# A change to a kernel

A Trainium2 kernel in raw Bass. Each change is traced through the code before it is run; then its result is given, and at the end why.

## The inputs

From the reference program:

~~~python
D_MODEL = 1024
BATCH = 1
SEQ = 512
DEPTH = 2
N_MIXERS = 2
EPS = 1e-6
NEG_INF = -1e30
HG_HEADS = 8
HG_DK = 128
HG_DV = D_MODEL // HG_HEADS
HG_CHUNK = 64
NSA_HEADS = 16
NSA_KV = 4
NSA_GROUP = NSA_HEADS // NSA_KV
NSA_HD = D_MODEL // NSA_HEADS
CMP_LEN = 32
CMP_STRIDE = 16
SEL_LEN = 64
SEL_TOPK = 16
WINDOW = 512
Q_BLOCK = 32
FORCED_SCORE = 1e4
D_FF = 2816
CONV_W = 3
DEPTH_2 = 1
D_MIX = D_MODEL
ATT_WIDTH = D_MIX // 2
POOL_WIDTH = D_MIX - ATT_WIDTH
HEAD_DIM = 64
N_HEADS = ATT_WIDTH // HEAD_DIM
IDX_HEADS = 4
IDX_DIM = 64
IDX_ROPE_DIM = 32
INDEX_TOPK = 256
POOL_WINDOWS = (2, 4, 8, 16)
N_POOL_GROUPS = len(POOL_WINDOWS)
POOL_CH = POOL_WIDTH // N_POOL_GROUPS
ROPE_THETA = 10000.0
NORM_EPS = 1e-6
Q_BLOCK_2 = 128
IN_SPLITS = (ATT_WIDTH, ATT_WIDTH, ATT_WIDTH, IDX_HEADS * IDX_DIM, IDX_DIM, IDX_HEADS, POOL_WIDTH)
IN_COLS = sum(IN_SPLITS)
_drawn_inputs = setup_inputs
def setup_inputs(seed=0):
    out = dict(first_inputs(seed))
    for name, value in second_inputs(seed + 1).items():
        if name != "x":
            out[name + "_2"] = value
    return out
def setup_inputs(seed=0):
    import zlib
    import numpy as np
    out = dict(_drawn_inputs(seed))
    spreads = {}
    factors = {'norm_mix': 4.153,
     'norm_ffn': 4.608,
     'hg_gnorm': 6.855,
     'nsa_cmp_pe': 4.018,
     'ffn_conv_b': 6.146,
     'ffn1_norm_2': 4.722,
     'mix_norm_2': 4.058,
     'q_norm_2': 8.0,
     'k_norm_2': 8.0,
     'ffn2_norm_2': 7.487,
     'pool_scale_2': 2.713}
    for name, (base, spread) in spreads.items():
        noise = np.random.default_rng([zlib.crc32(name.encode()), seed]).standard_normal(out[name].shape)
        drawn = base * np.exp(spread * noise) if base else spread * noise
        out[name] = __import__('jax').numpy.asarray(drawn.astype(out[name].dtype))
    for name, factor in factors.items():
        out[name] = (out[name] * factor).astype(out[name].dtype)
    return out
~~~

## The kernel

This version passes the check below. Parts that the changes do not touch are left out, as marked.

~~~python
import numpy as np
import concourse.bass as bass
import concourse.mybir as mybir
F32 = mybir.dt.float32
F32R = mybir.dt.float32r
I32 = mybir.dt.int32
ALU = mybir.AluOpType
ACT = mybir.ActivationFunctionType
AX = mybir.AxisListType
P = 128
S = 512
D = 1024
KD = D // P
TT = S // P
FF = 2816
KF = FF // P
EPS = 1e-6
NEG = -1e30
RAW = 4
SPL = 2
FIRST = 5
UP_GROUPS = KF // 2
# ... lines 23 to 26 left out
    cols, at = [], {}
    def put(name, a):
        a = np.asarray(a, np.float32).reshape(P, -1)
        at[name] = (sum(c.shape[1] for c in cols), a.shape[1])
# ... lines 31 to 54 left out
class Signal:
    def __init__(self, nc, name, table, found):
        self.sem, self.name, self.n = nc.alloc_semaphore(name), name, 0
        self.table, self.found = table, found
    def up(self, key, by=1):
# ... lines 60 to 62 left out
        return self.sem, by
    def more(self, key, by=16):
        self.n += by
        self.found[self.name, key] = self.n
        return self.sem, by
    def at(self, key):
        if not self.table:
            return self.sem, 1
        return self.sem, self.table[self.name, key]
class Lane:
    def __init__(self, e):
        self.e, self.passed = e, {}
    def wait_ge(self, sem, value):
        if self.passed.get(sem.name, 0) < value:
            self.e.wait_ge(sem, value)
            self.passed[sem.name] = value
SIGNALS = """
unit_multiplied vec_turned x_turned x_squares_summed mod_summed feature_sum
hg_scores hg_turned hg_states_in hg_out head_sum
dsa_scores dsa_turned dsa_out heads_turned
nsa_scores nsa_turned nsa_pair nsa_out pe_turned c_hidden c_value c_scores_by_key c_scores c_turned gates_turned index_heads index_scores pool_mixed out_turned
nsa_exp nsa_kept_act c_gate c_key_high c_kept c_exp c_probs
w_high small_act x_in h_high squared rstd act_evac hg_placed_act hg_turned_kept
head_rstd dsa_exp dsa_kept_act query_high heads_high index_kept relu
w_low mod_unit_added mod_ready small_vec vec_copied x_new scaled h_low dve_evac hg_placed hg_query hg_state head_scaled
nsa_max nsa_rec nsa_kept_vec pe_kept gates_kept c_hidden_bias c_hidden_out c_key_low c_value_kept c_zero_vec c_add c_max c_fac
dsa_max dsa_rec dsa_kept_vec head_summed
heads_low index_acc topk_max topk_out masked rotated_v tables_v pool_corrected pooled out_copied x_by_token x_by_token_kept
hid_conv hid_gated hid_low
squares_added
nsa_bias nsa_scaled key_twice c_zero c_bias c_less c_scaled
w_low_pool dsa_scaled
hg_key hg_total gated_g rotated_q rotated_k pool_step
silu hid_high
mod_rows mod_rows_kept squares_by_vector final_step hid_scaled pool_mean
first_copied up_part pool_sum feature_made
""".split()
class Kernel:
    def __init__(self, nc, io, const_at, table):
        self.nc, self.io, self.const_at = nc, io, const_at
        self.found = {}
        sem = lambda name: Signal(nc, name, table, self.found)
# ... lines 105 to 111 stand in the diff
        self.phase_landed = sem("phase_landed")
        self.pe, self.act, self.dve, self.pool, self.sp = (Lane(e) for e in (nc.tensor, nc.scalar, nc.vector, nc.gpsimd, nc.sync))
        self.vec_at, self.vec_rows = self.vectors()
        self.memory()
        self.plan()
    def __getitem__(self, name):
        return self.sig[name]
    def sb(self, name, shape, dt=F32, at=None):
        size = int(np.prod(shape[1:])) * 4
        if at is None:
            at = self.free
            self.free += (size + LINE - 1) // LINE * LINE
        assert at + size <= self.nc.sbuf_usable_end, (name, at + size)
        return self.nc.alloc_sbuf_tensor_at(name, shape, dt, offset=at)
    def memory(self):
        nc, sb = self.nc, self.sb
        self.free = (nc.sbuf_base + LINE - 1) // LINE * LINE
        self.const = sb("const", [P, self.const_at["ones"][0] + P])
        self.xT = sb("xT", [P, KD, S])
        self.h_at = self.free
        self.h_hi, self.h_lo = sb("h_hi", [P, KD, S], F32R), sb("h_lo", [P, KD, S], F32R)
        self.w_raw = [sb(f"w_raw{i}", [P, 1024]) for i in range(RAW)]
        self.w_hi = [sb(f"w_hi{i}", [P, 1024], F32R) for i in range(SPL)]
        self.w_lo = [sb(f"w_lo{i}", [P, 1024], F32R) for i in range(SPL)]
        self.m_at = self.free
        self.m_raw = [sb(f"m_raw{i}", [P, 1024]) for i in range(2)]
        self.m_acc = sb("m_acc", [P, 5, 1024])
# ... lines 139 to 142 left out
        self.ps = nc.alloc_psum_tensor("ps", [P, 8, S], F32)
        self.eps, self.lb, self.oml = self.small[:, 0:1], self.small[:, 8:16], self.small[:, 16:24]
        self.mod_rows = sb("mod_rows", [P, 1024], at=self.h_at)
        self.first = [self.m_raw[0][:, :], self.m_raw[1][:, :]] + [self.m_acc[:, k, :] for k in (2, 3, 4)]
# ... lines 147 to 152 left out
        at = ar + 81920 + 5 * 512
# ... lines 154 to 156 left out
        self.decay_at = {1: (wide[0], 0), 2: (wide[1], 0), 3: (self.m_acc[:, 4, :], 0), 4: (self.m_acc[:, 4, :], 512),
                         5: (self.m_acc[:, 4, :], 768), 6: (self.m_acc[:, 4, :], 896), 7: (self.m_acc[:, 4, :], 960)}
# ... lines 159 to 170 left out
        at = [self.m_at]
# ... lines 172 to 221 left out
        self.w_raw += [sb(f"w_raw{RAW + j}", [P, 1024], at=ar + 77824 + 4096 * j if j < 4 else m + 20480 + 4096 * (j - 4)) for j in range(MORE_RAW)]
# ... lines 223 to 228 left out
        for tag, base, sq in (("first", ar + 18432, None), ("hg", ar, None), ("ffn_a", ar, ar + 2 * KF * 2048), ("nsa", ar, None)):
# ... lines 230 to 250 left out
    def vectors(self):
        io, at, used = self.io, {}, [0] * 4
# ... lines 253 to 259 left out
        for name in ("norm_mix", "norm_ffn", "final_norm", "ffn1_norm_2", "mix_norm_2", "ffn2_norm_2"):
# ... lines 261 to 268 left out
    def plan(self):
        io, self.unit = self.io, {}
        self.units, self.loads, self.load_at, self.slot, self.slot_before, self.raw_before = [], [], {}, [], [], []
        raw_held, split_held, turn = {}, {}, {"raw": 0, "split": 0}
        self.blocks = {}
        self.mod_b = self.v["ada_b"].rearrange("p (l a k) -> p l a k", l=2, a=6)
        def load(key, pieces, slot=None):
            if slot is None:
                slot, turn["raw"] = turn["raw"], (turn["raw"] + 1) % RAW
# ... lines 278 to 281 left out
        def unit(width, fast=None, slots=SPL):
            u, slot = len(self.units), turn["split"] % slots
            turn["split"] = (slot + 1) % slots
# ... lines 285 to 303 left out
        def ffn(tag, gate_w, up_w, down_w):
            for g in range(PLAIN_GROUPS if tag in FAST else UP_GROUPS):
                pieces = both(gate_w, up_w, 2 * g)
                group((tag, g), lambda u, pieces=pieces: pieces(pairs_of(tag)[u]))
            if tag in FAST:
                for g in range(PLAIN_GROUPS, UP_GROUPS):
# ... lines 310 to 316 left out
            for half in halves_of(tag):
                for pair in range(UP_GROUPS):
                    one([(kk, slice(0, 512), down_w[(2 * pair + kk) * P:(2 * pair + kk + 1) * P, half * 512:half * 512 + 512])
# ... lines 320 to 326 left out
        ffn("ffn_a", io["ffn_w_up"][0][:, 0:FF], io["ffn_w_up"][0][:, FF:2 * FF], io["ffn_w_down"][0])
# ... lines 328 to 339 left out
        for gi, (_, c0, width) in enumerate(DSA_GROUPS):
            group(("dsa", gi), k_tiles(w, slice(c0, c0 + width)), width)
        for gi in HALVES:
            pieces = k_tiles(io["w_out_2"][0], slice(gi * 512, gi * 512 + 512))
            group(("dsa_out", gi), lambda u, pieces=pieces: pieces(OUT_PAIRS["dsa"][u]))
        ffn("ffn_d", io["ffn2_w_gate_2"][0], io["ffn2_w_up_2"][0], io["ffn2_w_down_2"][0])
    def raw_slot(self, u):
        fast = self.units[u][1]
        if fast is None:
            return self.loads[self.load_at[u]][1]
        return fast_slot(fast[1], WEIGHTS_IN.get(fast[2], PRODUCTS[fast[2]][0]))
    def raw(self, u):
        return self.w_raw[self.raw_slot(u)]
    def hi(self, u):
        return self.w_hi[self.slot[u]]
    def lo(self, u):
        return self.w_lo[self.slot[u]]
    def moving(self, feature, kt):
        if feature.startswith("t"):
            return self.feat[feature][:, kt, 0, :], self.feat[feature][:, kt, 1, :]
        kt, tok = kt + 4 * (feature[1] == "2"), slice(256 * (feature[2] == "2"), 256 * (feature[2] == "2") + 256)
        return self.h_hi[:, kt, tok], self.h_lo[:, kt, tok]
    def cb_of(self, tag, j):
        return self.gate_buf[:, j, :] if tag in FAST else self.cb[j][:, :]
    def half(self, t, width):
# ... lines 365 to 379 stand in the diff
HALVES = (1, 0)
PLAIN = {"ffn_b": "ffn_c", "ffn_c": "dsa_in", "dsa": "ffn_d"}
PLAIN_BEFORE = {h_tag: tag for tag, h_tag in PLAIN.items()}
PLAIN_SUMS = {"ffn_b": ("ffn_b", "final"), "ffn_c": ("ffn_c",), "dsa": ("dsa",)}
FAST = ("ffn_a", "ffn_b", "ffn_c", "ffn_d")
PLAIN_GROUPS = 2
MORE_RAW = 6
FAST_SPL = 3
PRODUCTS = {"p5": ("s1", "t1", "Y"), "p1": ("a11", "b11", "X"), "p7": ("s3", "t3", "Z"), "p6": ("s2", "t2", "W"),
            "p2": ("a12", "b21", "X"), "p4": ("a22", "t4", "Z"), "p3": ("s4", "b22", "Y")}
OPENING = ("p5", "p1", "p7", "p6")
WEIGHTS_IN = {"p5": "chain", "p6": "chain", "p3": "chain", "p7": "third"}
OPENS_WITH = {"chain": "a21", "third": "a11"}
LAST_READ = {"chain": "p3", "third": "p7", "a11": "p1", "a12": "p2", "a22": "p4"}
ADDED = {"p6": "a11", "p3": "a12"}
def fast_order():
    return [(g, p) for g in range(PLAIN_GROUPS, UP_GROUPS) for p in PRODUCTS]
def fast_slot(g, name):
    return ("chain", "third", "a11", "a12", "a22").index(name) + (0 if g % 2 else 5)
def sum_signal(g, name):
    return 2 * (g % 2) + (name == "third")
def fast_bank(tag, g, role):
    return up_banks(tag, g)["XYZW".index(role)]
def halves_of(tag):
    return (0, 1) if tag in ("ffn_c", "ffn_d") else HALVES
# ... lines 405 to 407 left out
    first = 4 * ((g + (tag in ("ffn_c", "ffn_d"))) % 2)
    return range(first, first + 4)
OUT_PAIRS = {"hg": (0, 1, 2, 3), "nsa": (0, 1, 2, 3), "dsa": (2, 3, 0, 1)}
# ... lines 411 to 416 left out
def norm_order(tag):
    return list(range(KD)) if tag == "first" else [4 * half + n for half in halves_of(tag) for n in range(4)]
# ... lines 419 to 431 left out
def sync_program(K):
    nc, sp = K.nc, K.sp
    def weights(n):
        key, slot, pieces = K.loads[n]
        raw_free(K, sp, key, K.raw_before[n])
        for kk, cols, src in pieces:
            two = K.w_raw[slot][:, :].rearrange("p (kk c) -> p kk c", kk=4 if type(key) is tuple else 2)
# ... lines 439 to 444 left out
                    nc.sync.dma_start(K.rows[first:first + n, tile, :], src).then_inc(*K.rows_landed.more("all"))
        if u >= FIRST:
            sp.wait_ge(*K["mod_ready"].at(("first", u - FIRST)))
        nc.sync.dma_start(K.first[u % FIRST], K.io["ada_w"][0, u % KD * P:(u % KD + 1) * P, u // KD * D:(u // KD + 1) * D]) \
            .then_inc(*K.first_landed[u % FIRST].up(u, 16))
        if u == 2 * KD - 4:
            weights(0)
    for n in range(1, len(K.loads)):
        weights(n)
    out = K.io["out"].rearrange("b (t p) d -> p (b t) d", p=P)
    for half in halves_of("ffn_d"):
        for t in range(TT):
            cols = slice(half * 512, half * 512 + 512)
            sp.wait_ge(*K["out_copied"].at((t, half)))
            nc.sync.dma_start(out[:, t:t + 1, cols], K.out_tok[:, t:t + 1, cols]).then_inc(*K.out_stored.more("all"))
    sp.wait_ge(*K.out_stored.at("all"))
def tensor_program(K):
    tensor_start(K)
    tensor_hgrn_in(K)
    tensor_hgrn_mix(K)
    tensor_out_proj(K, "hg")
    tensor_norm_rest(K, "hg", 6)
    K.pe.wait_ge(*K["x_new"].at(("hg", 7)))
    K.pe.wait_ge(*K["mod_unit_added"].at((1, 0, KD - 1)))
    tensor_mod_columns(K, (1, 0), 0, 5)
# ... lines 470 to 480 stand in the diff
    tensor_stay_busy(K, 7, 7)
    tensor_ffn(K, "ffn_b")
    tensor_ffn(K, "ffn_c")
    tensor_dsa_in(K)
    tensor_dsa_mix(K)
    tensor_ffn(K, "ffn_d")
def tensor_stay_busy(K, count, bank):
    for _ in range(count):
        K.nc.tensor.matmul(K.ps[:, bank, 0:256], K.ones, K.const[:, :], start=True, stop=True)
def tensor_start(K):
    nc, pe = K.nc, K.pe
    def turn_rows(tile):
        n = K.vec_rows[tile]
        nc.tensor.transpose(K.ps[:, 4 + tile, 0:n], K.rows[0:n, tile, :], K.ident[0:n, 0:n]) \
            .then_inc(*K["vec_turned"].up(tile))
    pe.wait_ge(*K.first_rows_landed.at("all"))
    turn_rows(0)
    pe.wait_ge(*K.x_landed.at("all"))
    for kt in range(KD):
        if kt >= 4:
            pe.wait_ge(*K["x_in"].at(kt - 4))
        for t in range(TT):
            ins = nc.tensor.transpose(K.ps[:, kt % 4, t * P:(t + 1) * P], K.xin[:, t, kt * P:(kt + 1) * P], K.ident)
        ins.then_inc(*K["x_turned"].up(kt))
    pe.wait_ge(*K.rows_landed.at("all"))
# ... lines 506 to 508 left out
    tensor_norm_rest(K, "first", 0)
    pe.wait_ge(*K["vec_copied"].at(3))
    for part in range(2):
        pe.wait_ge(*K["mod_ready"].at(("first", 8 * part + 7)))
        tensor_mod_columns(K, (0, part), part, 4 + part)
        tensor_stay_busy(K, 12 if part == 0 else 5, 7)
def tensor_mod_columns(K, part, slot, bank):
    for n in range(KD):
        ins = K.nc.tensor.matmul(K.ps[:, bank, n:n + 1], K.m_acc[:, slot, n * P:(n + 1) * P], K.ones[:, 0:1], start=True, stop=True)
    ins.then_inc(*K["mod_summed"].up(part))
def tensor_mod_rows(K, layer, bank):
    K.pe.wait_ge(*K["mod_unit_added"].at((0, 5, KD - 1)))
    for half in range(2):
        for slot in range(4):
            ins = K.nc.tensor.matmul(K.ps[32 * slot:32 * slot + 32, bank + half, :], K.ones[:, 0:32],
                                     K.m_acc[:, slot, half * 512:half * 512 + 512], start=True, stop=True)
# ... lines 525 to 530 left out
def tensor_square_sum(K, tag, kt):
    sq, order = K.scratch[tag][0], norm_order(tag)
# ... lines 533 to 540 left out
def tensor_norm_rest(K, tag, first):
    for kt in norm_order(tag)[first:]:
        tensor_square_sum(K, tag, kt)
def tensor_plain_sum(K, tag):
    for n, s in enumerate(PLAIN_SUMS[tag]):
        bank, total = (4 if tag == "ffn_c" else 0) + n, K.plain_sum[s]
        K.pe.wait_ge(*K["squares_by_vector"].at((s, 7)))
        K.pe.wait_ge(*K["x_new"].at((tag, norm_order(tag)[5])))
# ... lines 549 to 553 left out
def tensor_unit_products(K, tag, u, items, done=None, midway=None):
    n = 0
    for at, (out, lhsT, rhs, start, stop) in enumerate(items):
# ... lines 557 to 569 left out
def feature_items(K, u, banks, moving=None, count=KD, by_bank=False, first=0):
# ... lines 571 to 579 left out
def token_items(K, u, banks, width, by_bank=False, features=None, count=KD):
# ... lines 581 to 590 left out
def hid_items(K, u, n, banks, by_token, by_bank=False):
    items, pair = [], n % UP_GROUPS
    hi, lo, hid_hi, hid_lo = K.hi(u), K.lo(u), K.ring_hi[n % 2], K.ring_lo[n % 2]
    order = [(kk, t) for kk in range(2) for t in range(4)]
    for kk, t in sorted(order, key=lambda o: o[1]) if by_bank else order:
        out, opens, ends = K.ps[:, banks[t], :], pair == kk == 0, pair == UP_GROUPS - 1 and kk == 1
# ... lines 597 to 605 left out
def tensor_first_unit(K, h_tag, u0, banks, width=None):
# ... lines 607 to 625 left out
def tensor_group(K, h_tag, u0, banks, width=None, beside=None, tag=None, midway=None, first=False):
# ... lines 627 to 635 left out
        at = (u0 + u, pairs[u])
# ... lines 637 to 663 left out
def tensor_hgrn_mix(K):
# ... lines 665 to 687 left out
    def turn(h):
# ... lines 689 to 745 left out
    for i in range(KD + 5):
        if i < KD:
            scores(6, i)
        for after, fn in ((2, turn), (3, carry), (5, square_sum), (4, output)):
# ... lines 750 to 758 left out
def decay(K, m, h, heads):
    n = S >> m
    tile, at = K.decay_at[m] if m else (K.proj[:, 8:16, :].rearrange("p h t -> p (h t)"), 0)
    return tile[:, at + h * n:at + (h + heads) * n]
def ends(d, a):
    return d.rearrange("p (n a t) -> p n a t", a=2, t=1)[:, :, a, :]
def made_with(h, level):
    return (h | 1 if level <= 5 else h), level
def placed(K, n):
    return K["hg_placed_act"].at(n) if n >= level_number(5, 0) else K["hg_placed"].at(n | 1)
def tensor_out_proj(K, tag):
    pe = K.pe
    pe.wait_ge(*K["mod_ready"].at("mod05"))
    for i, gi in enumerate(HALVES):
        pe.wait_ge(*(K["head_scaled"].at(KD - 1) if i else K["head_rstd"].at((KD - 1, "ln"))))
        for u in range(4):
            tensor_out_unit(K, tag, i, u)
def tensor_out_unit(K, tag, i, u):
    gi, pair = HALVES[i], OUT_PAIRS[tag][u]
    at = K.unit[tag + "_out", gi] + u
    K.pe.wait_ge(*K["h_low"].at((tag + "_out", 2 * pair + 1)))
    K.pe.wait_ge(*w_low(K, at))
    def done(n):
        if i and n and tag not in PLAIN:
            tensor_square_sum(K, tag, norm_order(tag)[n + 2])
# ... lines 784 to 789 stand in the diff
    def beside(u):
        if u == 2:
            tensor_plain_sum(K, before)
    def emptied(g):
        if tag in FAST and g >= PLAIN_GROUPS:
            for role in "WZYX":
                pe.wait_ge(*fast_freed(K, tag, g, role))
        elif before:
            pe.wait_ge(*K["hid_scaled"].at((tag, g, 3)))
        else:
            pe.wait_ge(*K["hid_gated"].at((tag, g, 1)))
            pe.wait_ge(*K["hid_conv"].at((tag, g, 1, 2)))
    for g in range(PLAIN_GROUPS if tag in FAST else UP_GROUPS):
        if g < 2:
            tensor_ffn_banks(K, tag, g)
        else:
            emptied(g - 2)
        tensor_group(K, tag, K.unit[tag, g], up_banks(tag, g), beside=beside if before and g == 0 else None,
                     first=g == 0 and not before)
    if tag in FAST:
        tensor_fast_up(K, tag, emptied)
    for h, half in enumerate(halves_of(tag)):
        banks = range(4 * half, 4 * half + 4)
        emptied(UP_GROUPS - 2 + h)
        if tag in MOD_AMID and h:
            pe.wait_ge(*K["mod_ready"].at("mod1%d" % MOD_AMID[tag][0]))
        for pair in range(UP_GROUPS):
            u, final = K.unit[tag, "down"] + h * UP_GROUPS + pair, pair == UP_GROUPS - 1
            pe.wait_ge(*K["hid_low"].at((tag, h * UP_GROUPS + pair) if tag in FAST else (tag, pair, 1)))
            pe.wait_ge(*K["w_low"].at(u))
            def done(n, h=h):
                if h and n and tag == "ffn_a":
                    tensor_square_sum(K, tag, norm_order(tag)[n + 2])
            if tag == "ffn_d" and h:
                if pair == 0:
                    for t in range(TT):
                        pe.wait_ge(*K["x_by_token_kept"].at(t))
            if tag in FAST:
                items = hid_items(K, u, h * UP_GROUPS + pair, banks, tag == "ffn_d" and h == 1, by_bank=final)
            elif tag == "ffn_d" and h:
                items = token_items(K, (u, pair), banks, 512, by_bank=final, features=(K.hid_hi, K.hid_lo), count=KF)
            else:
                items = feature_items(K, (u, pair), banks, (K.hid_hi, K.hid_lo), KF, by_bank=final)
            tensor_unit_products(K, (tag, half), u, items, done if final else None)
            if tag == "ffn_d" and h == 0 and pair == 4:
                emptied(UP_GROUPS - 1)
                tensor_x_by_token(K, halves_of(tag)[1])
            if tag in MOD_AMID and h == 0 and pair == 8:
                part, slot = MOD_AMID[tag]
# ... lines 839 to 844 stand in the diff
def tensor_ffn_banks(K, tag, g):
    pe = K.pe
    if tag in PLAIN_BEFORE:
        before = PLAIN_BEFORE[tag]
        pe.wait_ge(*K["x_new"].at((before, norm_order(before)[4 * g + 3])))
        if g:
            pe.wait_ge(*K["rstd"].at((before, "ln")))
            if before == "ffn_b":
                pe.wait_ge(*K["final_step"].at("squares"))
        return
    before = {"ffn_a": "hg", "ffn_b": "nsa"}[tag]
    if g == 0:
        pe.wait_ge(*K["rstd"].at((before, "ln")))
    elif tag == "ffn_a":
        pe.wait_ge(*K["mod_ready"].at("mod10"))
    pe.wait_ge(*K["x_new"].at((before, 3)))
FREED_BY = {"X": "gate0", "Y": "gate1", "Z": "up0", "W": "u2"}
def fast_freed(K, tag, g, role):
    if role == "X" and tag not in PLAIN_BEFORE:
        return K["act_evac"].at((tag, "gate", g))
    return K["up_part"].at((tag, g, FREED_BY[role]))
def tensor_fast_up(K, tag, emptied):
    pe, ps = K.pe, K.ps
    for g, product in fast_order():
        u, (_, feature, role) = K.unit[tag, g, product], PRODUCTS[product]
        bank, opens = fast_bank(tag, g, role), product in OPENING
# ... lines 871 to 901 left out
def tensor_nsa_in(K):
# ... lines 903 to 920 left out
    for gi in range(5):
        if gi == 0:
            pe.wait_ge(*K["rstd"].at(("ffn_a", "ln")))
            pe.wait_ge(*K["x_new"].at(("ffn_a", 3)))
# ... lines 925 to 955 left out
def tensor_nsa_mix(K):
# ... lines 957 to 967 left out
    def turn(u, bank):
# ... lines 969 to 1036 left out
    for n in range(UNITS + 3):
# ... lines 1038 to 1061 left out
        if 0 <= n - 2 < UNITS:
            for bank in (4, 5, 6):
                turn(n - 2, bank)
# ... lines 1065 to 1077 left out
def tensor_dsa_in(K):
# ... lines 1079 to 1118 left out
    for gi, (name, _, width) in enumerate(DSA_GROUPS):
        if gi == INDEX:
            pe.wait_ge(*K["x_new"].at(("ffn_c", 3)))
        elif gi == KEYS:
            pe.wait_ge(*K["x_new"].at(("ffn_c", 7)))
# ... lines 1124 to 1136 left out
def tensor_dsa_mix(K):
# ... lines 1138 to 1151 left out
    def turn(u, bank):
# ... lines 1153 to 1183 left out
    for n in range(HEADS + 3):
# ... lines 1185 to 1202 left out
        if 0 <= n - 2 < HEADS:
            for bank in (4, 5, 6):
                turn(n - 2, bank)
# ... lines 1206 to 1216 left out
def tensor_store(K, t, half):
    n = 4 * half + t
    K.pe.wait_ge(*K["x_new"].at(("ffn_d", 4 * half + 3)))
# ... lines 1220 to 1222 left out
def scalar_program(K):
# ... lines 1224 to 1227 left out
    scalar_norm(K, "hg", "ffn_a", lambda kt: K.mod[:, 0, 3, kt:kt + 1], "mod05")
    scalar_ffn(K, "ffn_a", conv=True)
    scalar_rstd(K, "ffn_a")
    scalar_norm_apply(K, "ffn_a", "nsa_in", lambda kt: K.mod[:, 1, 0, kt:kt + 1], "ms11")
# ... lines 1232 to 1246 left out
    if fast is not None and fast[2] in ADDED:
        act.wait_ge(*K["pool_sum"].at((*fast[:2], PRODUCTS[fast[2]][0])))
    elif fast is not None and fast[2] in WEIGHTS_IN:
# ... lines 1250 to 1259 left out
    for tile, first, n, src in K.vec_at.values():
# ... lines 1261 to 1276 left out
def scalar_squares(K, tag, first, last):
    sq, order = K.scratch[tag][0], norm_order(tag)
    for n in range(first, last):
# ... lines 1280 to 1282 left out
        else:
            K.act.wait_ge(*K["x_new"].at((tag, kt)))
# ... lines 1285 to 1289 left out
def scalar_rstd(K, tag):
    act, rstd = K.act, K.scratch[tag][2]
    act.wait_ge(*K["x_squares_summed"].at((tag, norm_order(tag)[-1])))
# ... lines 1293 to 1295 left out
def scalar_norm_apply(K, tag, h_tag, bias, need=None):
# ... lines 1297 to 1302 left out
        K.nc.scalar.activation(hi, t, ACT.Identity, bias=bias(kt)).then_inc(*K["h_high"].up((h_tag, kt)))
# ... lines 1304 to 1307 left out
def scalar_norm(K, tag, h_tag, bias, need=None):
# ... lines 1309 to 1313 left out
def scalar_plain_high(K, tag, n):
    kt = norm_order(tag)[n]
    K.act.wait_ge(*K["x_new"].at((tag, kt)))
# ... lines 1317 to 1319 left out
def scalar_plain_square(K, tag, n):
    kt = norm_order(tag)[n]
    K.act.wait_ge(*K["x_new"].at((tag, kt)))
# ... lines 1323 to 1331 left out
    r, bank = (K.rstd_first if second else K.rstd_of[tag])[:, :], 4 if tag == "ffn_c" else 0
# ... lines 1333 to 1408 left out
        for after, fn in ((2, keep_turned), (5, rstd), (4, square), (6, high)):
# ... lines 1410 to 1443 left out
    K.nc.scalar.add_instruction(mybir.InstLoadActFuncSet(name=K.nc.get_next_instruction_name(), act_func_set_id=LN_EXP, ins=[], outs=[]))
# ... lines 1445 to 1448 left out
def scalar_features(K, tag, u):
    before = PLAIN_BEFORE.get(tag)
    if before and 2 <= u < 4:
        for kt in range(4 * (u - 2), 4 * (u - 2) + 4):
            K.act.wait_ge(*K["x_new"].at((before, kt)))
# ... lines 1454 to 1459 left out
def scalar_fast_up(K, tag, conv):
    nc, act, order, first = K.nc, K.act, fast_order(), K.unit[tag, PLAIN_GROUPS, "p5"]
# ... lines 1462 to 1476 left out
    for n, (g, product) in enumerate(order):
# ... lines 1478 to 1496 left out
        if g == UP_GROUPS - 1 and product in ("p7", "p6"):
            scalar_hid_high(K, tag, int(product == "p6"))
    if conv is not None:
        gate(UP_GROUPS - 1)
def scalar_hid_high(K, tag, n):
    pair, act = n % UP_GROUPS, K.act
    if n < 2:
        act.wait_ge(*K["unit_multiplied"].at(K.unit[tag, UP_GROUPS - 1, ("p5", "p7")[n]]))
    else:
        act.wait_ge(*K["unit_multiplied"].at(K.unit[tag, "down"] + n - 2))
    act.wait_ge(*K["hid_gated"].at((tag, pair, 1) if pair < PLAIN_GROUPS else (tag, pair)))
    K.nc.scalar.activation(K.ring_hi[n % 2][:, :, :], K.hid[:, 2 * pair:2 * pair + 2, :], ACT.Copy).then_inc(*K["hid_high"].up((tag, n)))
def scalar_ffn(K, tag, conv=False):
    nc, act = K.nc, K.act
    for g in range(PLAIN_GROUPS if tag in FAST else UP_GROUPS):
# ... lines 1512 to 1529 left out
    if tag in FAST:
        scalar_fast_up(K, tag, {"ffn_a": 0, "ffn_b": 1}.get(tag))
    down = K.unit[tag, "down"]
    for n in range(KF - 1):
# ... lines 1534 to 1538 left out
        if tag != "ffn_d" and 0 <= n - UP_GROUPS < 4:
            if tag in PLAIN:
                scalar_plain_high(K, tag, n - UP_GROUPS)
                scalar_plain_square(K, tag, n - UP_GROUPS)
            else:
                scalar_squares(K, tag, n - UP_GROUPS, n - UP_GROUPS + 1)
# ... lines 1545 to 1595 left out
        at, w = ROW_AT[t], (t + 1) * P
# ... lines 1597 to 1601 left out
        at, w = {4: (0, 512), 6: (1024, 256)}[bank]
# ... lines 1603 to 1731 left out
        at, w = ROW_AT[t], (t + 1) * P
# ... lines 1733 to 1737 left out
        at, w = {4: (0, 512), 6: (1024, 256)}[bank]
# ... lines 1739 to 1751 left out
        nc.scalar.activation(K.h_hi[:, 4 + n, :], K.ps[:, 4 + n, :], ACT.Copy, scale=K.v["pool_scale"][:, n:n + 1]) \
            .then_inc(*K["h_high"].up(("dsa_out", 4 + n)))
    for n in range(HEADS + 4):
        if 0 <= n - 3 < HEADS:
            keep_turned(n - 3, 4)
            if (n - 3) % 2 == 0:
                keep_turned(n - 3, 6)
        if n == 0:
            for pool in range(4):
                pool_mean(pool)
            for u in range(2):
                for t in (3, 2, 0):
                    weights(u, t)
            for pool in range(4):
                pooled_high(pool)
        if n < HEADS:
            for t in (3, 2, 0, 1) if n >= 2 else (1,):
                weights(n, t)
        if n >= 5 and n % 2:
            high((n - 5) // 2)
def vector_program(K):
    vector_start(K)
    vector_hgrn_in(K)
    vector_hgrn_mix(K)
    vector_out_proj(K, "hg", lambda kt: K.mod[:, 0, 2, kt:kt + 1], 4)
# ... lines 1777 to 1786 stand in the diff
    vector_norm_apply(K, "nsa", "ffn_b", lambda kt: K.mod[:, 1, 4, kt:kt + 1], lambda kt: K.mod[:, 1, 3, kt:kt + 1], "ms14")
    K.nc.vector.tensor_tensor(K.plain_gain["ffn_b"], K.v["final_norm"], K.v["ffn1_norm_2"], ALU.mult).then_inc(*K["small_vec"].up("gain"))
    vector_ffn(K, "ffn_b", lambda kt: K.mod[:, 1, 5, kt:kt + 1], conv=1)
    vector_ffn(K, "ffn_c", lambda kt: 0.5)
    vector_dsa_in(K)
    vector_dsa_mix(K)
    vector_dsa_out(K)
    vector_ffn(K, "ffn_d", lambda kt: 0.5)
def vector_split(K, u):
    if u >= len(K.units):
        return
    dve = K.dve
    dve.wait_ge(*K["w_high"].at(u))
    width = K.units[u][0]
    hi = K.half(K.hi(u), width).bitcast(F32)
    K.nc.vector.tensor_tensor(K.half(K.lo(u), width), K.half(K.raw(u), width), hi, ALU.subtract) \
        .then_inc(*K["w_low"].up(u))
def vector_mod_unit(K, m):
    dve, (layer, part, slot), kt = K.dve, MOD_BESIDE[m // KD], m % KD
    raw, acc, c = mod_buffer(K, m), K.m_acc[:, slot, :], K.cvec[:, kt:kt + 1]
    dve.wait_ge(*K.mod_landed[mod_signal(m)].at(m))
    if kt == 0:
        ins = K.nc.vector.tensor_scalar(acc, raw, c, None, ALU.mult)
    else:
        dve.wait_ge(*K["mod_unit_added"].at((layer, part, kt - 1)))
        ins = K.nc.vector.scalar_tensor_tensor(acc, raw, c, acc, ALU.mult, ALU.add)
    ins.then_inc(*K["mod_unit_added"].up((layer, part, kt)))
def vector_mod_add(K, layer, part, bank):
    K.dve.wait_ge(*K["mod_summed"].at((layer, part)))
    K.nc.vector.tensor_tensor(K.mod[:, layer, part, :], K.ps[:, bank, 0:KD], K.mod_b[:, layer, part, :], ALU.add) \
        .then_inc(*K["mod_ready"].up(f"mod{layer}{part}"))
# ... lines 1818 to 1823 left out
def vector_scales(K, layer, part, gain):
    dst = K.mod[:, layer, part, :]
    K.dve.wait_ge(*K["mod_ready"].at(f"mod{layer}{part}"))
    K.nc.vector.scalar_tensor_tensor(dst, dst, 1.0, K.v[gain][:, layer * KD:(layer + 1) * KD], ALU.add, ALU.mult) \
        .then_inc(*K["mod_ready"].up(f"ms{layer}{part}"))
def vector_start(K):
# ... lines 1830 to 1845 left out
    for u in range(2 * KD):
        part, kt, slot = u // KD, u % KD, u % FIRST
        acc, c = K.m_acc[:, part, :], K.cvec[:, kt:kt + 1]
# ... lines 1849 to 1858 left out
        elif u == KD + 4:
            vector_mod_add(K, 0, 0, 4)
    vector_split(K, 0)
    vector_mod_add(K, 0, 1, 5)
    vector_scales(K, 0, 1, "norm_mix")
# ... lines 1864 to 1871 left out
def vector_norm_apply(K, tag, h_tag, scale, bias, need=None):
# ... lines 1873 to 1889 left out
def vector_plain_low(K, tag, n):
    kt = norm_order(tag)[n]
# ... lines 1892 to 1900 left out
def vector_plain_tail(K, tag, gain, unit):
    order = norm_order(tag)
# ... lines 1903 to 1920 left out
def vector_final_x(K, kt):
# ... lines 1922 to 1927 left out
    K.nc.vector.scalar_tensor_tensor(K.xT[:, kt, :], K.xT[:, kt, :], K.v["final_norm"][:, kt:kt + 1], K.rstd_first[:, :],
                                     ALU.mult, ALU.mult).then_inc(*K["x_new"].up(("final", kt)))
# ... lines 1930 to 1958 left out
def vector_hgrn_mix(K):
# ... lines 1960 to 1963 left out
        n, (_, _, _, scT, ps) = level_number(-1, 2 * p + 1), hgrn_pair(K, p)
# ... lines 1965 to 1968 left out
        n, hs, (_, _, _, scT, ps) = level_number(m, 2 * p + 1), 1 << m, hgrn_pair(K, p)
# ... lines 1970 to 2032 left out
    vector_scales(K, 0, 4, "norm_ffn")
# ... lines 2034 to 2038 left out
        for after, fn in ((3, states), (5, normed), (6, low)):
            if 0 <= i - after < KD:
                fn(i - after)
def vector_add_to_x(K, tag, kt, gain):
    x = K.xT[:, kt, :]
    if tag.startswith("ffn"):
        last = K.unit[tag, "down"] + (halves_of(tag).index(kt // 4) + 1) * UP_GROUPS - 1
# ... lines 2046 to 2048 left out
    K.nc.vector.scalar_tensor_tensor(x, K.ps[:, kt, :], gain(kt), x, ALU.mult, ALU.add).then_inc(*K["x_new"].up((tag, kt)))
def vector_out_proj(K, tag, gain, beside=None):
# ... lines 2051 to 2103 left out
def vector_fast_up(K, tag, conv):
    nc, dve, first, before = K.nc, K.dve, K.unit[tag, PLAIN_GROUPS, "p5"], PLAIN_BEFORE.get(tag)
    gate_buf, gate_raw, u2 = K.gate_buf, K.gate_raw, K.u2[:, :, :]
    early, late = slice(0, 256), slice(256, 512)
    part = lambda g, name: K["up_part"].at((tag, g, name))
# ... lines 2109 to 2121 left out
    def gated(g):
        dve.wait_ge(*K["silu"].at((tag, g)))
        dve.wait_ge(*(part(g, "up0") if before is None else part(g, "scaled")))
        nc.vector.tensor_tensor(two(g), two(g), gate_buf[:, :, :], ALU.mult).then_inc(*K["hid_gated"].up((tag, g)))
    order = fast_order()
    for n, (g, product) in enumerate(order):
# ... lines 2128 to 2138 left out
        if product == "p6":
            dve.wait_ge(*K["first_copied"].at((tag, g)))
            nc.vector.tensor_tensor(u2, bank(g, "W"), u2, ALU.subtract).then_inc(*made(g, "u2"))
            dve.wait_ge(*part(g, "u2"))
            nc.vector.tensor_tensor(two(g)[:, :, late], u2, bank(g, "Z"), ALU.add).then_inc(*made(g, "u3"))
            dve.wait_ge(*part(g, "u3"))
# ... lines 2145 to 2150 left out
        elif product == "p3":
            late_gate = gate_buf if conv is None else gate_raw
            nc.vector.tensor_tensor(late_gate[:, :, late], bank(g, "Y"), u2, ALU.subtract).then_inc(*made(g, "gate1"))
            if conv is None:
                dve.wait_ge(*part(g, "gate1"))
# ... lines 2156 to 2161 left out
        if g == UP_GROUPS - 1 and product in ("p6", "p2"):
            vector_hid_low(K, tag, int(product == "p2"))
    if conv is not None:
        end_conv(UP_GROUPS - 1)
    gated(UP_GROUPS - 1)
def vector_hid_low(K, tag, n):
    pair, ring = n % UP_GROUPS, n % 2
    K.dve.wait_ge(*K["hid_high"].at((tag, n)))
    K.nc.vector.tensor_tensor(K.ring_lo[ring][:, :, :], K.hid[:, 2 * pair:2 * pair + 2, :], K.ring_hi[ring][:, :, :].bitcast(F32), ALU.subtract) \
        .then_inc(*K["hid_low"].up((tag, n)))
def vector_ffn(K, tag, gain, conv=None):
    nc, dve, cb = K.nc, K.dve, [K.cb_of(tag, j) for j in range(2)]
    before = PLAIN_BEFORE.get(tag)
    if conv is not None:
        wt, bias = K.v[f"conv_w{conv}"].rearrange("p (w k) -> p w k", w=3), K.v[f"conv_b{conv}"]
    for g in range(PLAIN_GROUPS if tag in FAST else UP_GROUPS):
# ... lines 2178 to 2214 left out
                nc.vector.tensor_tensor(ups[j], K.ps[:, banks[2 + j], :], factors, ALU.mult).then_inc(*K["hid_scaled"].up((tag, g, 2 + j)))
        if tag in FAST and g == PLAIN_GROUPS - 1:
            vector_split(K, u0 + 7)
        for j in range(2):
            dve.wait_ge(*K["silu"].at((tag, g, j)))
            if conv is None:
                dve.wait_ge(*K["hid_scaled"].at((tag, g, 2 + j)))
            nc.vector.tensor_tensor(K.hid[:, 2 * g + j, :] if tag in FAST else cb[j], cb[j], ups[j], ALU.mult).then_inc(*K["hid_gated"].up((tag, g, j)))
        for j in range(0 if tag in FAST else 2):
            hi = K.hid_hi[:, 2 * g + j, :]
            dve.wait_ge(*K["hid_high"].at((tag, g, j)))
            nc.vector.tensor_tensor(K.hid_lo[:, 2 * g + j, :], cb[j], hi.bitcast(F32), ALU.subtract) \
                .then_inc(*K["hid_low"].up((tag, g, j)))
    if tag in FAST:
        vector_fast_up(K, tag, conv)
    down, order = K.unit[tag, "down"], norm_order(tag)
    if tag == "ffn_c":
        dve.wait_ge(*K["x_new"].at(("final", KD - 1)))
    for n in range(KF - 1):
        vector_split(K, down + n + 2)
        if tag in FAST and n + 2 < KF:
            vector_hid_low(K, tag, n + 2)
        for m in mods_beside(tag, n):
            vector_mod_unit(K, m)
        if tag in MOD_AMID and n == 9:
# ... lines 2240 to 2245 stand in the diff
        if tag in PLAIN and 0 <= n - UP_GROUPS < 4:
            vector_plain_low(K, tag, n - UP_GROUPS)
        if tag == "ffn_d" and 2 <= n - UP_GROUPS < 6:
            vector_store(K, n - UP_GROUPS - 2, order[0] // 4)
    if tag in PLAIN:
        vector_plain_tail(K, tag, gain, down + KF + 1)
    elif tag == "ffn_d":
        for t in range(TT):
            vector_add_by_token(K, t, halves_of(tag)[1], gain(0))
    else:
        for kt in order[4:]:
            vector_add_to_x(K, tag, kt, gain)
def vector_nsa_in(K):
    nc, dve = K.nc, K.dve
    def clear():
        dve.wait_ge(*K["mod_summed"].at((1, 4)))
        nc.vector.memset(K.c_hs[:, :, :], 0.0)
        nc.vector.memset(K.vbd[:, :, :, :], 0.0).then_inc(*K["c_zero_vec"].up(0))
    def keep_positions():
        pe = K.ps[0:64, 4, 0:64].rearrange("p (a l) -> p a l", a=2)
        dve.wait_ge(*K["pe_turned"].at(0))
        dve.wait_ge(*K["c_zero"].at(0))
        nc.vector.tensor_copy(K.nc_kv[0:64, :, 4, 0:32], pe)
        nc.vector.tensor_copy(K.nc_kv[64:P, :, 4, 0:31], pe[:, :, 1:32]).then_inc(*K["pe_kept"].up(0))
    def evac(gi, n):
# ... lines 2271 to 2318 left out
        at, w, head = ROW_AT[t], (t + 1) * P, unit_of(u)[1]
# ... lines 2320 to 2399 left out
def vector_dsa_in(K):
    nc, dve = K.nc, K.dve
    rounds = iter([(t, n) for t in (3, 2, 1) for n in range(P // 8)])
    def part(t):
        return K.mask[:, K.mask_off[t]:K.mask_off[t] + (t + 1) * P]
    def top_k_rounds(number):
        for _ in range(number):
            t, n = next(rounds)
            m, mx8 = part(t), K.small[:, 192:200]
# ... lines 2409 to 2434 left out
    def index_scores(t):
        w, m = (t + 1) * P, part(t)
# ... lines 2437 to 2482 left out
    at, w = ROW_AT[t], (t + 1) * P
# ... lines 2484 to 2497 left out
        at, w = {5: (512, 512), 6: (1024, 256)}[bank]
# ... lines 2499 to 2525 left out
        if n in (4, 6):
            vector_split(K, K.unit["dsa_out", 1] + n // 2 - 2)
        if n >= 5 and n % 2:
            low((n - 5) // 2)
def vector_add_by_token(K, t, half, gain):
    x = K.out_tok[:, t, half * 512:(half + 1) * 512]
    K.dve.wait_ge(*(K["unit_multiplied"].at(K.unit["ffn_d", "down"] + KF - 1) if t == TT - 1 else K["feature_sum"].at((("ffn_d", half), t))))
    K.nc.vector.scalar_tensor_tensor(x, K.ps[:, 4 + t, :], gain, x, ALU.mult, ALU.add).then_inc(*K["out_copied"].up((t, half)))
def vector_store(K, t, half):
    K.dve.wait_ge(*K["out_turned"].at((t, half)))
    K.nc.vector.tensor_copy(K.out_tok[:, t, half * 512:(half + 1) * 512], K.ps[:, 4 * half + t, :]) \
        .then_inc(*K["out_copied"].up((t, half)))
def gpsimd_program(K):
    K.pool.wait_ge(*K["mod_ready"].at("mod01"))
    for m in range(5):
        o, w = K.const_at[f"level{m}"]
        K.nc.gpsimd.dma_start(K.c2[f"level{m}"], K.io["const2"][:, o:o + w]).then_inc(*K.levels_landed.more("hg"))
    for m in range(34):
        gpsimd_mod_load(K, m)
        if 13 <= m < 20:
            gpsimd_decay(K, m - 12)
    gpsimd_hgrn_mix(K)
    for m in range(34, 39):
        gpsimd_mod_load(K, m)
    gpsimd_squares(K, "hg")
# ... lines 2551 to 2563 stand in the diff
    gpsimd_squares(K, "nsa")
    gpsimd_features_raw(K, "ffn_b")
    gpsimd_sums(K, "ffn_b")
    for m in range(MODS_A, 80):
        gpsimd_mod_load(K, m)
    gpsimd_plain_squares(K, "ffn_b")
    if "ffn_c" in FAST:
        gpsimd_sums(K, "ffn_c")
    gpsimd_plain_squares(K, "ffn_c")
    gpsimd_phase(K, "dsa", "ffn_c")
    gpsimd_dsa(K)
    gpsimd_plain_squares(K, "dsa")
    gpsimd_sums(K, "ffn_d")
def gpsimd_features_raw(K, tag):
    K.pool.wait_ge(*K["h_low"].at((tag, KD - 1)))
    for j in range(4):
        two = slice(2 * j, 2 * j + 2)
        K.pool.wait_ge(*K["w_low"].at(K.unit[tag, 0] + min(j + 3, 5)))
        K.nc.gpsimd.tensor_tensor(K.features_raw[:, two, :], K.h_hi[:, two, :].bitcast(F32), K.h_lo[:, two, :].bitcast(F32), ALU.add) \
            .then_inc(*K["pool_sum"].up((tag, "raw", j)))
def gpsimd_sums(K, tag):
    def add(g, name, block, after, value):
        slot = fast_slot(g, after)
        K.pool.wait_ge(*value)
        out = K.w_raw[slot][:, :].rearrange("p (kk c) -> p kk c", kk=4)
        K.nc.gpsimd.dma_start(out, K.blocks[tag, g, block], accum_op=ALU.add).then_inc(*K.sum_landed[sum_signal(g, after)].up((tag, g, name), 16))
# ... lines 2590 to 2595 left out
    def summed(g, product, after):
        chain, block = K.w_raw[fast_slot(g, "chain")][:, :], ADDED[product]
        K.pool.wait_ge(*K.raw_landed[fast_slot(g, block)].at((tag, g, block)))
        K.pool.wait_ge(*K["w_low"].at(K.unit[tag, g, after]))
        K.nc.gpsimd.tensor_tensor(chain, chain, K.w_raw[fast_slot(g, block)][:, :], ALU.add).then_inc(*K["pool_sum"].up((tag, g, PRODUCTS[product][0])))
    first(PLAIN_GROUPS)
    third(PLAIN_GROUPS)
    for g in range(PLAIN_GROUPS, UP_GROUPS):
        summed(g, "p6", "p5")
        if g + 1 < UP_GROUPS:
            first(g + 1)
        summed(g, "p3", "p6")
        if g + 1 < UP_GROUPS:
            third(g + 1)
def gpsimd_square(K, tag, n):
    sq, acc, order = K.scratch[tag][0], K.sq_sum[tag], norm_order(tag)
    K.pool.wait_ge(*K["squared"].at((tag, order[n])))
    if n > 1:
        K.pool.wait_ge(*K["squares_added"].at((tag, n - 1)))
    K.nc.gpsimd.tensor_tensor(acc[:, :], sq[0][:, :] if n == 1 else acc[:, :], sq[n % 2][:, :], ALU.add) \
        .then_inc(*K["squares_added"].up((tag, n)))
def gpsimd_squares(K, tag):
    for n in range(1, 4):
        gpsimd_square(K, tag, n)
def gpsimd_plain_squares(K, tag):
    for n in range(1, 4):
        for s in PLAIN_SUMS[tag]:
            sq, total = K.plain_sq[s], K.plain_sum[s][:, :]
            K.pool.wait_ge(*K["squared"].at((s, n)))
            if n > 1:
                K.pool.wait_ge(*K["squares_added"].at((s, n - 1)))
            K.nc.gpsimd.tensor_tensor(total, sq[0][:, :] if n == 1 else total, sq[n % 2][:, :], ALU.add) \
                .then_inc(*K["squares_added"].up((s, n)))
# ... lines 2629 to 2635 stand in the diff
    elif started:
        tag = "ffn_a" if m < MODS_A else "ffn_b"
        K.pool.wait_ge(*K["unit_multiplied"].at(K.unit[tag, "down"] - 1))
        K.pool.wait_ge(*K["hid_gated"].at((tag, UP_GROUPS - 1)))
    K.nc.gpsimd.dma_start(mod_buffer(K, m), K.io["ada_w"][layer, kt * P:(kt + 1) * P, part * D:(part + 1) * D]) \
        .then_inc(*K.mod_landed[mod_signal(m)].up(m, 16))
def gpsimd_decay(K, m):
    K.pool.wait_ge(*(K["hg_total"].at(m - 1) if m > 1 else K["small_vec"].at(("f", KD - 1))))
    d = decay(K, m - 1, 0, KD)
    K.nc.gpsimd.tensor_tensor(decay(K, m, 0, KD).unsqueeze(2), ends(d, 0), ends(d, 1), ALU.mult).then_inc(*K["hg_total"].up(m))
def gpsimd_hgrn_mix(K):
    nc, pool = K.nc, K.pool
    def key_pair(m, p):
        k, hs = hgrn_pair(K, p)[2], 1 << m
        if m:
            pool.wait_ge(*K["hg_scores"].at(level_number(m, 2 * p + 1)))
            pool.wait_ge(*K["hg_key"].at((2 * p + 1, m)))
            pool.wait_ge(*K["hg_total"].at(m))
        else:
            pool.wait_ge(*K["hg_scores"].at(level_number(-1, 2 * p + 1)))
            pool.wait_ge(*K["small_vec"].at(("f", 2 * p + 1)))
        first = halves(k, hs)[:, :, 0, :]
        nc.gpsimd.tensor_tensor(first, first, ends(decay(K, m, 2 * p, 2), 1).broadcast_to([P, S // hs, hs]), ALU.mult) \
            .then_inc(*K["hg_key"].up((2 * p + 1, m + 1)))
    def key(m, h):
# ... lines 2661 to 2663 left out
        first = halves(k, hs)[:, :, 0, :]
# ... lines 2665 to 2682 left out
def gpsimd_phase(K, tag, after):
    nc = K.nc
    K.pool.wait_ge(*(K["hid_gated"].at((after, UP_GROUPS - 1)) if after in FAST and after in PLAIN else K["hid_low"].at((after, UP_GROUPS - 1, 1)) if after in PLAIN else
                     K["x_squares_summed"].at((after, norm_order(after)[-1]))))
# ... lines 2687 to 2699 left out
def gpsimd_nsa(K):
# ... lines 2701 to 2714 left out
    def both_halves(n):
        pool.wait_ge(*K["dve_evac"].at(("nsa", 3, n)))
        for half in range(2):
            own, other, at = own_rows(half), own_rows(half + 1), 2 * n + half
            for part, t in enumerate((K.nk, K.nk_lo)):
                pool.wait_ge(*(K["key_twice"].at((n, half, 0)) if part else K["key_twice"].at((n, 0, 1)) if half else
                               K["key_twice"].at((n - 1, 1, 1)) if n else K["c_bias"].at((0, 3))))
                nc.gpsimd.tensor_copy(t[other, at, :], t[own, at, :].bitcast(F32)).then_inc(*K["key_twice"].up((n, half, part)))
# ... lines 2723 to 2826 left out
    K = Kernel(nc, io, const_at, table)
# ... lines 2828 to 2852 left out
~~~

## The check

Each version is built for the chip and then run in the instruction-level simulator with its race detector on. The run must end, and the outputs must be finite and agree with the reference within bounds. A version can fail by a data race, a semaphore race, a deadlock, NaN or inf, wrong values, a read of memory that it has not written, or a refusal by the build. The simulator fills memory that was never written with NaN and refuses most reads of bytes that still belong to an earlier tile.

## Change 1, to the kernel above

~~~diff
--- before.py
+++ after.py
@@ -105,7 +105,7 @@
         self.sig = {n: sem(n) for n in SIGNALS}
         self.raw_landed = [sem(f"raw_landed{i}") for i in range(RAW + MORE_RAW)]
         self.sum_landed = [sem(f"sum_landed{i}") for i in range(4)]
-        self.mod_landed = [sem(f"mod_landed{i}") for i in range(3)]
+        self.mod_landed = [sem(f"mod_landed{i}") for i in range(4)]
         self.first_landed = [sem(f"first_landed{i}") for i in range(FIRST)]
         self.first_rows_landed, self.rows_landed, self.x_landed = sem("first_rows_landed"), sem("rows_landed"), sem("x_landed")
         self.levels_landed, self.out_stored = sem("levels_landed"), sem("out_stored")
@@ -365,15 +365,15 @@
         return t[:, :].rearrange("p (a b) -> p a b", a=2)[:, :, 0:width]
 MODS_HG, MODS_A = 40, 72
 def mod_signal(m):
-    return m % 3 if MODS_HG <= m < MODS_A else m % 2
+    return m % 4 if MODS_HG <= m < MODS_A else m % 2
 def mod_buffer(K, m):
     if m >= MODS_A:
         return K.m_acc[:, 2 + m % 2, :]
-    return (K.m_raw[0][:, :], K.m_raw[1][:, :], K.m_acc[:, 4, :])[mod_signal(m)]
+    return (K.m_raw[0][:, :], K.m_raw[1][:, :], K.m_acc[:, 4, :], K.w_raw[RAW][:, :])[mod_signal(m)]
 def mods_beside(tag, n):
     if tag == "ffn_a":
-        first = MODS_HG + n + (n + 1) // 2
-        return range(first, min(first + 1 + (n + 1) % 2, MODS_A))
+        turn = n - 1 - (n > UP_GROUPS)
+        return range(MODS_HG + 2 * turn, MODS_HG + 2 * turn + 2) if n != UP_GROUPS and 0 <= turn < (MODS_A - MODS_HG) // 2 else ()
     return range(MODS_A + n, MODS_A + n + 1) if tag == "ffn_b" and n < KD else ()
 MOD_BESIDE = [(0, 2, 0), (0, 3, 1), (0, 4, 2), (0, 5, 3), (1, 0, 0), (1, 1, 0), (1, 2, 1), (1, 3, 2), (1, 4, 3), (1, 5, 4)]
 POOL_SQUARES = ("hg", "ffn_a", "nsa")
@@ -470,11 +470,7 @@
     tensor_stay_busy(K, 4, 7)
     tensor_ffn(K, "ffn_a")
     tensor_norm_rest(K, "ffn_a", 6)
-    K.pe.wait_ge(*K["x_new"].at(("ffn_a", 7)))
-    for part in (2, 3, 4):
-        K.pe.wait_ge(*K["mod_unit_added"].at((1, part, KD - 1)))
-        tensor_mod_columns(K, (1, part), part - 1, part + 3)
-    tensor_stay_busy(K, 1, 3)
+    tensor_stay_busy(K, 4, 7)
     tensor_nsa_in(K)
     tensor_nsa_mix(K)
     tensor_norm_rest(K, "nsa", 6)
@@ -784,6 +780,7 @@
     items = feature_items(K, (at, pair), range(4 * gi, 4 * gi + 4), by_bank=u == 3, first=2 * OUT_PAIRS[tag][0])
     tensor_unit_products(K, (tag, gi), at, items, done if u == 3 else None)
 MOD_AMID = {"ffn_a": (1, 0), "ffn_b": (5, 4)}
+MODS_IN_SECOND_HALF = {2: 2, 4: 3, 8: 4}
 def tensor_ffn(K, tag):
     pe = K.pe
     before = PLAIN_BEFORE.get(tag)
@@ -839,6 +836,11 @@
                 emptied(UP_GROUPS - 1)
                 pe.wait_ge(*K["mod_unit_added"].at((1, part, KD - 1)))
                 tensor_mod_columns(K, (1, part), slot, 0)
+            if tag == "ffn_a" and h and pair in MODS_IN_SECOND_HALF:
+                part = MODS_IN_SECOND_HALF[pair]
+                pe.wait_ge(*K["x_new"].at((tag, norm_order(tag)[3])))
+                pe.wait_ge(*K["mod_unit_added"].at((1, part, KD - 1)))
+                tensor_mod_columns(K, (1, part), part - 1, part + 3)
             if h and 1 <= pair < 5:
                 if tag == "ffn_d":
                     tensor_store(K, pair - 1, halves_of(tag)[0])
@@ -1777,10 +1779,9 @@
     vector_norm_apply(K, "hg", "ffn_a", lambda kt: K.mod[:, 0, 4, kt:kt + 1], lambda kt: K.mod[:, 0, 3, kt:kt + 1], "ms04")
     vector_mod_add(K, 1, 0, 5)
     vector_ffn(K, "ffn_a", lambda kt: K.mod[:, 0, 5, kt:kt + 1], conv=0)
+    vector_mod_add(K, 1, 4, 7)
+    vector_scales(K, 1, 4, "norm_ffn")
     vector_norm_apply(K, "ffn_a", "nsa_in", lambda kt: K.mod[:, 1, 1, kt:kt + 1], lambda kt: K.mod[:, 1, 0, kt:kt + 1], "ms11")
-    for part in (2, 3, 4):
-        vector_mod_add(K, 1, part, part + 3)
-    vector_scales(K, 1, 4, "norm_ffn")
     vector_nsa_in(K)
     vector_nsa_mix(K)
     vector_out_proj(K, "nsa", lambda kt: K.mod[:, 1, 2, kt:kt + 1])
@@ -2240,6 +2241,8 @@
             vector_mod_add(K, 1, MOD_AMID[tag][0], 0)
             if tag == "ffn_a":
                 vector_scales(K, 1, 1, "norm_mix")
+        if tag == "ffn_a" and n - UP_GROUPS - 2 in MODS_IN_SECOND_HALF:
+            vector_mod_add(K, 1, MODS_IN_SECOND_HALF[n - UP_GROUPS - 2], MODS_IN_SECOND_HALF[n - UP_GROUPS - 2] + 3)
         if n == UP_GROUPS:
             for kt in order[:4]:
                 vector_add_to_x(K, tag, kt, gain)
@@ -2551,13 +2554,13 @@
     gpsimd_mod_load(K, 39)
     gpsimd_features_raw(K, "ffn_a")
     gpsimd_sums(K, "ffn_a")
-    for m in range(MODS_HG, MODS_HG + 20):
+    for m in range(MODS_HG, MODS_HG + 24):
         gpsimd_mod_load(K, m)
     for n in range(1, 4):
         gpsimd_square(K, "ffn_a", n)
-        for m in range(MODS_HG + 18 + 2 * n, MODS_HG + 20 + 2 * n):
+        for m in range(MODS_HG + 22 + 2 * n, MODS_HG + 24 + 2 * n):
             gpsimd_mod_load(K, m)
-    for m in range(MODS_HG + 26, MODS_A):
+    for m in range(MODS_HG + 30, MODS_A):
         gpsimd_mod_load(K, m)
     gpsimd_phase(K, "nsa", "ffn_a")
     gpsimd_nsa(K)
@@ -2629,7 +2632,7 @@
 def gpsimd_mod_load(K, m):
     layer, part, slot = MOD_BESIDE[m // KD]
     kt = m % KD
-    started, ahead = (0, 2) if m < MODS_HG else (MODS_HG, 3) if m < MODS_A else (MODS_A, 2)
+    started, ahead = (0, 2) if m < MODS_HG else (MODS_HG, 4) if m < MODS_A else (MODS_A, 2)
     if m - ahead >= started:
         before = MOD_BESIDE[(m - ahead) // KD]
         K.pool.wait_ge(*K["mod_unit_added"].at((before[0], before[1], (m - ahead) % KD)))
~~~

### Trace

1. Hunks in order.
 - `mod_landed` grows from 3 to 4 signals.
 - `mod_signal` becomes `m % 4` for 40..71, and `mod_buffer` gains `K.w_raw[RAW]`, which is w_raw[4].
 - `mods_beside` now gives two mods per trip, starting at n=1 and skipping n=11.
 - `tensor_program` loses the `x_new` wait and three column sums after ffn_a. Its stay-busy goes from one matmul in bank 3 to four in bank 7.
 - `MODS_IN_SECOND_HALF` is new, and `tensor_ffn` makes the column sums for parts 2, 3 and 4 in banks 5, 6 and 7 inside the second down half.
 - `vector_program` moves `vector_mod_add(K, 1, 4, 7)` and its scale to just before the norm apply. Parts 2 and 3 move into the loop of `vector_ffn`.
 - `gpsimd_program` shifts its load ranges, and `gpsimd_mod_load` runs 4 ahead.

2. Do the loads and uses cover 40..71? With UP_GROUPS = 11, n=0 gives turn -1 and nothing. n=1 gives 40,41; n=10 gives 58,59; n=11 is empty; n=12 gives 60,61; n=17 gives 70,71; n=18 gives turn 16, which is refused. The Pool ranges are 40..63, then 64,65, 66,67, 68,69 beside the three squares, then 70,71. Each m appears once on each side.

3. Do DMAs in flight share a semaphore? Four buffers have four signals, and load m waits for `mod_unit_added` of m-4, which has the same residue. So m=44 on signal 0 follows the use of m=40. At the start, 40..43 wait for `K["unit_multiplied"].at(K.unit[tag, "down"] - 1)` and `hid_gated`. Loads 38 and 39 were consumed before ffn_a, since the PE waits for `mod_unit_added` (1,0,7). Load 72 goes back to two signals, behind the same kind of wait on ffn_b. One semaphore per slot is what the Trainium skill's DMA page asks for.

4. Is w_raw[4] free? `fast_slot` gives 4 to a22 of odd g, last at g=9. Its high and low splits precede that unit's products, and `unit_multiplied` for the last fast unit follows them. The down loads turn modulo RAW=4, so they use slots 0..3. Its bytes are ar+77824 to ar+81920. The ffn_a squares begin at ar+90112, which is w_raw[7]. Other views in that region are in left-out lines. Anything live during the up phase must already be disjoint from w_raw[4]. The nsa phase loads wait for `x_squares_summed` of the last tile, which follows every mod unit on the vector queue. No printed line shows an overlap.

5. Can the new waits form a cycle? Part 2 is complete at vector n=8, part 3 at n=13 (56..63 use n=9,10,12,13), part 4 at n=17. The PE wants part 2 after unit down+13, part 3 after down+15, part 4 after down+19. Unit down+19 needs `hid_low` 19, made at n=17 before mods 70,71 in the same trip, and those do not depend on the PE passing that unit. The vector waits for `mod_summed` at n=15 (pair 2, unit 13) and n=17 (pair 4, unit 15), both of which the PE can reach. Pool loads 64,65 for n=14 follow square 1, whose `squared` comes from ACT at n=12. Mods 68,69 for n=16 follow square 3, from ACT at n=14. No cycle is found.

6. Do the column sums overwrite first-half results in banks 5..7? halves are (1, 0), so the first half holds banks 4..7. The new lines wait for `K["x_new"].at((tag, norm_order(tag)[3]))`, kt=7, the last of the four drained at n=11. The second half accumulates in banks 0..3, so `start=True` in 5..7 clears no open down group. The bank used by `tensor_square_sum` is in left-out lines. Operands are those of the old call (m_acc slots 1, 2, 3 with ones).

7. Who drains each bank? The vector condition is `n - UP_GROUPS - 2 in MODS_IN_SECOND_HALF`, so n = 15, 17, 21. The loop is `range(KF - 1)`, ending at n=20. Part 4 is therefore never added in the loop, which fits the separate `vector_mod_add(K, 1, 4, 7)` after `vector_ffn`. No part is added twice or lost. The scale for (1,4) waits for its own "mod14".

8. Bank 7 then holds the (1,4) sums in columns 0:8 from unit down+19 until that late vector instruction. What does the PE do meanwhile? After `tensor_ffn` come `tensor_norm_rest(K, "ffn_a", 6)` and `tensor_stay_busy(K, 4, 7)`. The latter runs `K.nc.tensor.matmul(K.ps[:, bank, 0:256], K.ones, K.const[:, :], start=True, stop=True)` with bank 7, overwriting columns 0:256 on all 128 partitions, the eight columns included.

9. Is that write ordered after the read? The vector order is `x_new` for kt 0..3 at the end of `vector_ffn`, then `vector_mod_add(K, 1, 4, 7)`, which reads `K.ps[:, bank, 0:KD]` and raises `mod_ready` for "mod14". The stay-busy function has no wait. The norm rest handles order[6] and order[7], kt 2 and 3, whose squares depend on `x_new`. `x_new` of kt 3 is raised by the instruction before the read, so it does not show that the read has ended. The earlier PE wait on `mod_ready` is for "mod11" only. Lines 533 to 540 of the square sum are left out, but squares need nothing from "mod14". The removed code put stay-busy in bank 3, away from 5..7, so this clash is new.

10. How does it show? On likely timing the DVE reads soon after its last `x_new`, while the PE waits for ACT to square and then sums. The values may well come out right. Still, read and write touch the same PSUM bytes with no semaphore between them, and the Trainium skill's PSUM page says a bank and quadrant accessed by two engines must be guarded by semaphores, since the hardware does not arbitrate. A late DVE read would take the sums of the constant matmul as modulation.

11. Do the remaining hunks add anything? The removed PE wait on `x_new` (ffn_a, 7) guarded banks 5..7, now guarded by kt=7 inside the loop. Parts 2 and 3 in banks 5 and 6 are read at n=15 and 17, before the last `x_new`, and stay-busy does not touch those banks.

12. Weighing: loads, signals, buffers and waits hold together on the printed lines. The one fault is the unordered pair in bank 7, the stay-busy matmuls against `vector_mod_add(K, 1, 4, 7)`. It is present whatever the timing, so the race detector should report it before any wrong number is seen. The forecast is a data race.

Verdict before the run: it fails with a data race (chance of passing: 9 in 100).

### Result

The version failed with a data race.

~~~text
PsumBankConflict: PSUM bank conflict (core 0): PE WRITE(ps) and the earlier DVE READ(ps) both use PSUM bank 7, partitions 0-31, and nothing orders them: the earlier instruction is DVE instruction #560 and engine PE is only synchronized with DVE instructions through #559.
Prior Instruction I-19986 : DVE TensorTensor wait:S[mod_summed]>=8 out=[dt.float32@mod_64_set+80:[[96, 128], [1, 8]]] in=[dt.float32@ps_set+3584:[[4096, 128], [1, 8]], dt.float32@vecs_66_set+80:[[512, 128], [1, 8]]] op=AluOpType.add  update:S[mod_ready]++1
Current Instruction I-5499 :  PE Matmult out=[dt.float32@ps_set+3584:[[4096, 128], [1, 256]]] in=[dt.float32@const_49_set:[[256, 128], [1, 256]], dt.float32@const_49_set+128:[[256, 128], [1, 128]]] start_tensor_calc=True stop_tensor_calc=True tile_size=(128, 128) tile_position=(0, 0) 
~~~

## Trying a fix

Steps 8 and 9 found this. DVE #560 is `vector_mod_add(K, 1, 4, 7)`, reading 8 columns at `ps` byte 3584, bank 7; the Matmult over 256 columns is `tensor_stay_busy(K, 4, 7)`. PE is synchronized only through #559, so it needs a wait for "mod14", raised by #560.

~~~diff
--- before.py
+++ after.py
@@ -471,4 +471,5 @@
     tensor_ffn(K, "ffn_a")
     tensor_norm_rest(K, "ffn_a", 6)
+    K.pe.wait_ge(*K["mod_ready"].at("mod14"))
     tensor_stay_busy(K, 4, 7)
     tensor_nsa_in(K)
~~~

The "mod14" increment is attached to the instruction that reads bank 7, so the busy matmuls and every later PE write follow that read. No cycle arises: the DVE needs only `mod_summed` for (1, 4), raised inside `tensor_ffn`, and its last down results, all before the new wait. No space or signal count changes. What remains is a fault hidden behind the first, chiefly a left-out view over `w_raw[RAW]` or a left-out bank guard in `tensor_nsa_in`. Chance of passing: 85 in 100.

The patched version passed the check.

The run confirms that waiting for "mod14" orders bank 7, in the simulator only, as the patched version was not run on a chip. It cures the fault and keeps the whole change, but the stay-busy matmuls can no longer overlap the mod add. "`ps` byte 3584" is wrong: 3584 counts fp32 elements, 7·512, which is byte 14336. The forecast's remaining risks rested on left-out lines. No other printed place needs mending.

## Why change 1 failed

The ordering rule comes from the message: a PE write to a bank and quadrant must be ordered after an earlier DVE read of the same bank and quadrant. Before the change the stay-busy matmul used bank 3, apart from the sums in banks 5 to 7. The PSUM page says that such a pair overlapping on one bank and quadrant raises `PSUM_COLLISION` without arbitration, so a chip can end with that error and wrong data (not run).

The trace in hindsight. The forecast of the trace was right, by the right cause. Step 8 decided it by following bank 7 past `tensor_ffn` into the stay-busy matmuls, and step 9 found nothing ordering them after the read.

One statement in step 9 is false: "The earlier PE wait on `mod_ready` is for "mod11" only". The PE also waits earlier for "mod05" in `tensor_out_proj` and for "mod10" in `tensor_ffn_banks`. Neither covers "mod14", so the finding stands.

Step 4 rests on left-out lines for its down-load slots ("so they use slots 0..3") and for other views. The patched version keeps the new loads, `w_raw[RAW]` and the column sums, so the simulator accepts them despite the doubts of steps 3 to 7; the chip remains unsettled.

To carry over. When a change moves a PSUM result, its drain or a TensorE write that follows, look at every later TensorE write to the same bank and quadrant, filler matmuls included. Find the wait, or chain of waits, that puts each such write after the drain itself rather than only after the instruction in front of it.
